# A change to a kernel

A Trainium2 kernel in raw Bass. Each change is traced through the code before it is run; then its result is given, and at the end why.

## The inputs

From the reference program:

~~~python
D_MODEL = 1024
BATCH = 1
SEQ = 512
DEPTH = 2
GRID_W = 64
CTX_LEN = 256
HEAD_DIM = 64
N_Q_HEADS = 8
N_KV_HEADS = 2
GQA_GROUP = N_Q_HEADS // N_KV_HEADS
ATTN_WIDTH = N_Q_HEADS * HEAD_DIM
KV_WIDTH = N_KV_HEADS * HEAD_DIM
CONV_GROUPS = 4
CONV_WIDTH = CONV_GROUPS * 64
CONV_K = 3
FOURIER_GROUPS = 4
FOURIER_GROUP_DIM = 64
FOURIER_WIDTH = FOURIER_GROUPS * FOURIER_GROUP_DIM
N_BRANCHES = 3
D_FF = 4 * D_MODEL
Q_BLOCK = 128
ROPE_THETA = 10000.0
ROPE_HALF = HEAD_DIM // 2
EPS = 1e-6
N_MOD = 6
OFF_B = 0
OFF_C = OFF_B + CONV_WIDTH
OFF_X = OFF_C + CONV_WIDTH
OFF_F = OFF_X + CONV_WIDTH
OFF_Q = OFF_F + FOURIER_WIDTH
OFF_K = OFF_Q + ATTN_WIDTH
OFF_V = OFF_K + KV_WIDTH
OFF_G = OFF_V + KV_WIDTH
IN_WIDTH = OFF_G + N_BRANCHES * D_MODEL
N_EVEN = (DEPTH + 1) // 2
N_ODD = DEPTH // 2
CONF_WIDTH = D_MODEL // 2
CONF_KERNEL = 31
LRU_WIDTH = D_MODEL // 2
LRU_HEADS = 8
LRU_HEAD_DIM = LRU_WIDTH // LRU_HEADS
LRU_CONV = 4
LRU_C = 8.0
AB_OUT = CONF_WIDTH + LRU_WIDTH
def setup_inputs(seed=0):
    out = dict(first_inputs(seed))
    for name, value in second_inputs(seed + 1).items():
        if name != "x":
            out[name + "_2"] = value
    return out
def setup_inputs(seed=0):
    import zlib
    import numpy as np
    out = dict(_drawn_inputs(seed))
    spreads = {}
    factors = {'ctx': 2.874,
     'g_q': 8.0,
     'g_k': 8.0,
     'conf_ln_b_2': 3.896,
     'lru_b_a_2': 22.341,
     'lru_b_x_2': 8.0}
    for name, (base, spread) in spreads.items():
        noise = np.random.default_rng([zlib.crc32(name.encode()), seed]).standard_normal(out[name].shape)
        drawn = base * np.exp(spread * noise) if base else spread * noise
        out[name] = __import__('jax').numpy.asarray(drawn.astype(out[name].dtype))
    for name, factor in factors.items():
        out[name] = (out[name] * factor).astype(out[name].dtype)
    return out
~~~

## The kernel

This version passes the check below. Parts that the changes do not touch are left out, as marked.

~~~python
import itertools
from contextlib import ExitStack
import numpy as np
import concourse.bass as bass
from concourse import mybir
F32 = mybir.dt.float32
F32R = mybir.dt.float32r
ALU = mybir.AluOpType
ACT = mybir.ActivationFunctionType
AX_X = mybir.AxisListType.X
P = 128
D = 1024
KB = D // P
SEQ = 512
CTX = 256
DEPTH = 2
HEAD = 64
N_HEADS = 8
N_MOD = 6
FF = 4096
FF2 = 2816
EPS = 1e-6
R = 4
TILE = KB * P
LEAD = 3
FFN_GROUPS = ((0, 8), (8, 8), (16, 6))
FFN_TILES = sum(2 * n + KB for _, n in FFN_GROUPS)
KT_ALL = (SEQ + CTX) // P
Z_B, Z_C, Z_X, Z_F, Z_Q, Z_K = 0, 2, 4, 6, 8, 12
FIRST = 2 * KB
FIRST_AGAIN = {14: 4, 15: 5}
HALF_GROUPS = {(0, "ctx"): (0, 8, 16), (0, "main"): (1, 0, 0), (1, "main"): (1, 0, 0)}
MOD_STEPS = tuple((i, k, s) for i in range(N_MOD) for k in range(KB) for s in range(2 if i < 2 else 1))
MOD_AT = tuple(u for u in range(60) for _ in range(2 if u % 16 == 4 else 1))
MOD_BUFFERS = 3
assert len(MOD_STEPS) == len(MOD_AT)
def mod_last(i, k):
    return max(n for n, (a, b, _) in enumerate(MOD_STEPS) if (a, b) == (i, k))
FRONT = (Z_F, Z_F + 1, Z_K, Z_Q, "dft", Z_Q + 1, "mix", Z_Q + 2, Z_Q + 3,
         Z_C, Z_X, Z_B, Z_C + 1, Z_X + 1, Z_B + 1, Z_K + 1)
HEAD_BLOCKS = (Z_K, Z_Q, Z_Q + 1, Z_Q + 2, Z_Q + 3)
M_ORDER = (6, 7, 0, 1, 2, 3, 4, 5)
CONF_WIDTH = 31
QK_ORDER = (0, 4, 1, 5, 2, 6, 3, 7)
WARM, WARM_MIXED, WARM_POST = (4, 2, 8), (0, 2, 11), (2, 2, 11)
TAP_STEPS = 6
DVE_TAPS = (0,) + tuple(range(4 * TAP_STEPS + 1, CONF_WIDTH))
# ... lines 48 to 53 stand in the diff
def tap_at(b, j, i):
    return divmod((4 * b + j) * TAP_STEPS + i, 32)
def mix_tiles(stream):
    return 2 if stream == "main" else 1
def fill_tiles(layer, stream):
    of, g0, n = HALF_GROUPS[layer, stream]
    out = []
    for i in range(16):
        out.append(("gate", i))
        for g in range(g0 + n * i // 16, g0 + n * (i + 1) // 16):
            out += [("mod", 2 * g), ("mod", 2 * g + 1)]
        if i % 4 == 3:
            out.append(("branch", i // 4))
    return out
def vector_columns():
    cols, at = {}, 0
    for name, n in (
        ("c", 8), ("c_ctx", 8), ("b_mod0", 48), ("b_mod1", 48),
        ("g1_0", 8), ("g1_1", 8), ("g2_0", 8), ("g2_1", 8),
        ("w_conv0", 6), ("w_conv1", 6), ("gq0", 1), ("gq1", 1), ("gk0", 1), ("gk1", 1),
        ("pre_mix0", 8), ("pre_mix1", 8), ("post_mix0", 8), ("post_mix1", 8),
        ("pre_ffn0", 8), ("pre_ffn1", 8), ("post_ffn0", 8), ("post_ffn1", 8),
        ("ab_b", 16), ("conf_w", 31 * 4), ("conf_b", 4), ("ln_g", 4), ("ln_b", 4),
        ("lru_w", 16), ("lru_b", 4), ("lru_ba", 4), ("lru_bx", 4), ("lru_lam", 4),
        ("ml_b", 16), ("ml_bg", 1), ("head_g", 8),
    ):
        cols[name] = (at, n)
        at += n
    return cols, at
VCOL, N_VCOL = vector_columns()
def plan():
    steps, at = [], 0
    def add(kind, n, layer=0, stream="main"):
        nonlocal at
        steps.append((kind, layer, stream, at))
        at += n
    def block(layer, stream):
        if (layer, stream) == (0, "main"):
            add("norm1", 0, layer, stream)
            add("roots", 0, 1, "ctx")
        add("front", 15 + mix_tiles(stream), layer, stream)
        add("attn", len(fill_tiles(layer, stream)), layer, stream)
        add("merge", 12, layer, stream)
        add("w_o", 8, layer, stream)
        if (layer, stream) == (0, "ctx"):
            add("x_roots", 0)
        add("norm2", 0, layer, stream)
        add("ff", 64, layer, stream)
    add("mod", FIRST)
    add("norm1", 0, 0, "ctx")
    block(0, "ctx")
    block(0, "main")
    add("kv_norm1", 2, 1, "main")
    block(1, "main")
    add("pre_mix", 0, 0)
    add("ab", AB_TILES)
    add("mix_out", 8, 0)
    add("post_mix", 0, 0)
    add("pre_ffn", 0, 0)
    add("ffn", FFN_TILES, 0)
    add("post_ffn", 0, 0)
    add("ml_in", 10)
    add("mlstm", 15)
    add("mix_out", 8, 1)
    add("post_mix", 0, 1)
    add("pre_ffn", 0, 1)
    add("ffn", FFN_TILES, 1)
    add("post_ffn", 0, 1)
    return steps, at
def stream_tiles(w):
# ... lines 124 to 177 left out
    for kind, layer, stream, at in plan()[0]:
# ... lines 179 to 183 left out
        elif kind == "front":
            for block in FRONT:
                if block == "dft":
                    dft()
                elif block == "mix":
                    mix(SEQ if stream == "main" else CTX)
                else:
                    cols(w["w_in"][layer], block * P, 1)
# ... lines 192 to 294 left out
    def now(self, sem, more=0):
        n = self.n.get(id(sem), 0) + more
        if self.i is not None and id(sem) in self.per:
# ... lines 298 to 300 left out
    def next(self, sem, n=1):
# ... lines 302 to 312 left out
def build(nc, ws, vecs, mats, ropes, x_in, ctx_in, bv_in, out, upto=None):
# ... lines 314 to 317 left out
    with ExitStack() as stack:
        def sb(name, shape, dt=F32):
            return stack.enter_context(nc.sbuf_tensor(name, shape, dt))
        def sem(name):
            return stack.enter_context(nc.semaphore(name))
# ... lines 323 to 358 left out
        ring = stack.enter_context(nc.psum_tensor("ring", [P, R, SEQ], F32))
# ... lines 360 to 446 left out
        s_x = sem("residual_ready")
        s_conv = sem("conv_ready")
        s_gate = sem("lru_gates_ready")
        s_gread = sem("lru_gates_read")
        s_rec = sem("recurrent_input_ready")
        s_rec_hi = sem("recurrent_input_upper")
        s_rec_lo = sem("recurrent_input_lower")
        s_ci = sem("conv_input_ready")
        s_columns = [sem(f"conv_columns_loaded{b}") for b in range(4)]
        s_pe_taps = sem("taps_of_tensor_engine_done")
        s_gx = sem("gated_input_ready")
        s_dec = sem("decays_ready")
        s_dec_sq = sem("decays_squared")
        s_one_less = sem("one_less_square_ready")
        s_drive = sem("drive_root_ready")
        s_lru = sem("lru_out_ready")
        s_lru_hi = sem("lru_out_upper")
        s_lru_lo = sem("lru_out_lower")
        s_mean = sem("ln_mean_ready")
        s_cent = sem("ln_centred")
        s_ln_sq = sem("ln_squares_ready")
        s_ln_sum = sem("ln_square_sums_ready")
        s_conv_sum = sem("conv_blocks_added")
        s_ln_sq_sum = sem("ln_squares_added")
        s_ln_root = sem("ln_root_ready")
        s_ln_rstd = sem("ln_rstd_ready")
        s_ln_spread = sem("ln_rstd_spread")
        s_ln = sem("ln_scaled")
        s_conf_hi = sem("conformer_upper")
        s_conf_lo = sem("conformer_lower")
        s_mix_sq = sem("mixed_squares_ready")
        s_mix_sum = sem("mixed_squares_added")
        s_h_sq = sem("residual_squares_ready")
        s_h_sum = sem("residual_squares_added")
        s_h_spread = sem("deferred_rstd_spread")
        s_h_rstd = sem("deferred_rstd_ready")
        s_scaled = sem("first_tiles_scaled")
        s_v_first = sem("first_values_ready")
        s_act = sem("activated")
        s_lam = sem("decay_ready")
        s_row = sem("gate_rows_ready")
        s_col = sem("gate_columns_ready")
        s_row_at = [sem(f"row_at_all_partitions{i}") for i in range(2)]
        s_gated = sem("numerator_gated")
        s_diag = sem("diagonal_ready")
        s_thr = sem("threshold_ready")
        s_normed = sem("head_normed")
        s_qk_hi = sem("qk_upper_ready")
        s_prod = sem("weights_ready")
        s_prod_hi = sem("weights_upper_ready")
        s_den = sem("denominator_ready")
        s_den_sq = sem("denominator_squared")
        s_total = sem("head_total_ready")
        s_acc = sem("squares_summed")
        s_first_hi = sem("first_normed_block_upper")
        s_rstd = sem("rstd_ready")
        s_rspread = sem("rstd_spread")
        s_first_in = [sem(f"first_mod_weights_loaded{t}") for t in range(FIRST)]
        s_first = sem("first_mod_weights_multiplied")
        s_first_rows = sem("first_mod_rows_copied")
        s_first_cols = sem("first_mod_columns_ready")
        s_xc_sq = sem("ctx_squares_ready")
        s_first_shift = sem("first_shift_ready")
        s_x_sq = sem("x_squares_ready")
        s_x_added = sem("x_squares_added")
        s_x_sum = sem("x_squares_summed")
        s_x_root = sem("x_roots_ready")
        s_mod_cols = sem("mod_columns_ready")
        s_mod_in = [sem(f"mod_weights_loaded{i}") for i in range(MOD_BUFFERS)]
        s_mod_read = sem("mod_weights_used")
        s_chunk_sum = sem("mod_products_summed")
# ... lines 518 to 523 stand in the diff
        def x_of(stream):
            return x if stream == "main" else xc
        def first_row(i):
            return ring[:, 2 * i, 0:2 * P]
        def first_rows(i):
            return scr[:, 3 - i, CTX:]
        def two_blocks(buf, b):
            return buf[:, b:b + 2, :].rearrange("p a b -> p (a b)")
        def first_tile(t):
            if t < R:
                return raw[:, t, :]
            if t in FIRST_AGAIN:
                return first_tile(FIRST_AGAIN[t])
            if t < 2 * R:
                return two_blocks(x, 2 * (t - R))
            return two_blocks(z, 2 * (t - 2 * R))
        def first_columns(i):
            return bank[2 + i][:, 0:2 * KB].rearrange("p (j q s) -> p q j s", j=2, s=2)
        bias_rows, bias_columns = scr[0:8, 1, 0:P], bank[2][:, 2 * KB:2 * KB + 8]
        xc_squares = z[:, 12:16, :].rearrange("p a b -> p (a b)")
        x_total = z[:, 0:2, CTX:]
        def x_square(k):
            return x_total if k == 0 else z[:, 2 + 2 * (k % 2):4 + 2 * (k % 2), CTX:]
        def summed(kind, layer, stream):
            return kind in ("roots", "norm2", "post_mix", "post_ffn") or (kind, layer) == ("pre_mix", 0)
        def first_roots(stream):
            return small[:, 56:60] if stream == "main" else small[:, 60:64]
        first_main = first_roots("main")
        CTX_BLOCKS = {**{56 + k: (k,) for k in range(6)}, 62: (6, 7)}
        CTX_LOWS = {**{57 + k: (k,) for k in range(5)}, 62: (5, 6), 63: (7,)}
        def ctx_normed(k):
            return z[:, k // 2 % 2, k % 2 * CTX:(k % 2 + 1) * CTX]
        def ctx_shift(k):
            return mod[:, 1, k:k + 1, 1:2].rearrange("p a b -> p (a b)")
        CTX_K, ctx_k_square = Z_B, z[:, Z_B + 1, :CTX]
        def summed_at(kind, layer, stream):
            return 0 if (kind, layer, stream) == ("roots", 0, "ctx") else 2
        root_cols, rstd_cols = small[:, 48:52], small[:, 52:56]
        def halves(ap):
            return ap.rearrange("p (g m) -> p g m", g=2)
        def by_parity(ap):
            return ap.rearrange("p (m g) -> p g m", g=2)
        def gate_out(i):
            m, branch = M_ORDER[i // 2], i % 2
            return scr[:, m % 2, :] if branch else z[:, m, :]
        def attn_gate(m):
            return z[:, 12 + m if m < 4 else 4 + m, :]
        class Fill:
            def __init__(self, layer, stream, first, shares):
                self.first, self.T, self.layer, self.of = first, length(stream), layer, HALF_GROUPS[layer, stream][0]
                self.tiles = fill_tiles(layer, stream)
                self.places = 2 if stream == "main" else 4
                self.job, self.reader, self.columns = [], [], {}
                n = {"act": 0, "dve": 0}
                def job(by):
                    n[by] += 1
                    self.reader.append((by, n[by]))
                due = None
                for t, (kind, i) in enumerate(self.tiles):
                    if kind != "mod" or i % 2 == 0:
                        self.job.append(len(self.reader))
                        for _ in range(4 if kind == "branch" else 1):
                            job("dve" if kind == "branch" else "act")
                    else:
                        self.job.append(self.job[-1])
                    if due is not None and (kind == "gate" or t == len(self.tiles) - 1):
                        self.columns[t] = (due, len(self.reader))
                        job("dve")
# ... lines 592 to 597 left out
                total = sum(cost[kind] for kind, _ in self.tiles)
                self.ends, at = [0], 0
                for t, (kind, _) in enumerate(self.tiles):
# ... lines 601 to 686 left out
                turns = 0
            for u in range(turns * size, n):
                body(first + u, u, 0)
        def at(ap, block, off):
            if isinstance(off, int):
                return ap[:, block, :]
            return ap[:, bass.ds(off + block, 1), :].rearrange("p o n -> p (o n)")
        @block.sync
        def _(sp):
            sp.dma_start(vec[:, :], vecs).then_inc(s_vec, 16)
            for t in range(FIRST):
                if t in FIRST_AGAIN:
                    sp.wait_ge(s_first, FIRST_AGAIN[t] + 1)
                if t == FIRST - 2:
                    sp.dma_start(raw[:, 0, :], ws[FIRST]).then_inc(loaded[0], 16)
                sp.dma_start(first_tile(t), ws[t]).then_inc(s_first_in[t], 16)
                if t == R - 1:
                    sp.dma_start(mat[:, :], mats).then_inc(s_mat, 16)
                if t == 2 * R - 1:
                    sp.dma_start(xc[:, :, :], ctx_in.rearrange("(k p) t -> p k t", p=P)).then_inc(s_ctx, 16)
                    sp.dma_start(bias_rows, bv_in.rearrange("o (h p) -> (o h) p", p=P)).then_inc(s_bv, 16)
            for u in range(1, R):
                sp.dma_start(raw[:, u, :], ws[FIRST + u]).then_inc(loaded[u], 16)
            sp.wait_ge(s_first, FIRST)
            sp.dma_start(x[:, :, :], x_in.rearrange("(k p) t -> p k t", p=P)).then_inc(s_in, 16)
            def load(t, at_index, after):
                sp.wait_ge(w_ready, after)
                sp.dma_start(raw[:, t % R, :], at_index).then_inc(loaded[t % R], 16)
            def loads(a, b):
                with sp.Fori(0, (b - a) // R, 1) as i:
                    for u in range(R):
                        sp.wait_ge(w_ready, i * R + (a + u - R + 1))
                        sp.dma_start(raw[:, u, :], ws[bass.ds(i * R + (a + u), 1)].rearrange("o p n -> (o p) n"))\
                            .then_inc(loaded[u], 16)
            def mod_load(tile):
                if tile >= MOD_BUFFERS:
                    sp.wait_ge(s_mod_read, mod_last(*divmod(tile - MOD_BUFFERS, KB)) + 1)
                sp.dma_start(mod_weights(tile), ws[n_tiles + tile]).then_inc(s_mod_in[tile % MOD_BUFFERS], 16)
            def shifted_columns(b):
                sp.wait_ge(s_ci, b + 1)
                for s in range(4):
                    for j in range(4):
                        sp.dma_start(conv_columns(b)[32 * s:32 * s + 32, j, 1 + s:], z[32 * j:32 * j + 32, b, 0:SEQ - 1 - s])\
                            .then_inc(s_columns[b], 16)
            mid = -(-ff_main // R) * R
            end = mid + 64
            loads(FIRST + R, mid)
            for t in range(mid, end):
                load(t, ws[t], t - R + 1)
                for tile in range(N_MOD * KB):
                    before = MOD_AT[mod_last(*divmod(tile - MOD_BUFFERS, KB))] if tile >= MOD_BUFFERS else -LEAD - R
                    if t == max(mid, ff_main + before + LEAD + R):
                        mod_load(tile)
            last = n_tiles // R * R
            ab0 = ab_first // R * R
            ab1 = -(-(ab_first + AB_TILES + R) // R) * R
            loads(end, ab0)
            for t in range(ab0, ab1):
                n = t - ab_first
                if n == AB_GAP:
                    sp.wait_ge(w_ready, t - R + 1)
                    sp.sem_inc(loaded[t % R], 16)
                else:
                    if AB_TAPS <= n - R < AB_TILES:
                        sp.wait_ge(tile_done, t + 1)
                    load(t, ws[t], t - R + 1)
                if n in AB_COLUMNS:
                    shifted_columns(AB_COLUMNS.index(n))
# ... lines 755 to 764 stand in the diff
            def split(c, off=0):
                t = c + LEAD
                if isinstance(off, int) and t >= n_tiles:
                    return
                if isinstance(off, int) and t in raw_tiles:
                    act.wait_ge(w_hi_ready, t)
                    act.sem_inc(w_hi_ready, 1)
                    return
                act.wait_ge(loaded[t % R], off * (16 // R) + 16 * ((t - FIRST) // R + 1))
                act.wait_ge(tile_done, off + (t + 1))
                nc.scalar.activation(w_hi[:, t % R, :], raw[:, t % R, :], ACT.Copy).then_inc(w_hi_ready, 1)
            def done(c, off=0):
                act.wait_ge(tile_done, off + (c + 1 + R))
            def begun(at_tile):
                act.wait_ge(post, at_tile + R)
            def squares(src, n, T, residual=False):
                for k in range(n):
                    if residual:
                        act.wait_ge(s_x, C.next(s_x))
                    if k >= 2:
                        act.wait_ge(ss_ready, C.next(ss_ready))
                    nc.scalar.activation(scr[:, k % 2, :T], src(k), ACT.Square).then_inc(sq_ready, 1)
                act.wait_ge(ss_ready, C.next(ss_ready, min(n, 2)))
            def root(ps, T, count):
                nc.scalar.activation(scr[:, 2, :T], ps[:, :T], ACT.Sqrt, bias=eps[:, 0:1], scale=1.0 / count)\
                    .then_inc(root_ready, 1)
            def upper(n, src, dst, bias=None, then=None, first=hi_ready):
                for k in range(n):
                    if k == 4 and then:
                        then()
                    act.wait_ge(t_ready, C.next(t_ready))
                    made = hi_ready if k else first
                    if bias is None:
                        nc.scalar.activation(dst(k), src(k), ACT.Copy).then_inc(made, 1)
                    else:
                        nc.scalar.activation(dst(k), src(k), ACT.Identity, bias=bias(k)).then_inc(made, 1)
            def column_roots(T, cols=root_cols):
                n = T // P
                nc.scalar.activation(cols[:, 0:n].rearrange("p (a b) -> p a b", b=1), banks[:, 0:n, 0:1], ACT.Sqrt,
                                     bias=eps[:, 0:1], scale=1.0 / D).then_inc(root_ready, 1)
            def root_table():
                nc.scalar.activation(unused_root[:, :], eps[:, 0:1], ACT.Sqrt)
            def gain_norm(first, is_summed):
                begun(first)
                if is_summed:
                    act.wait_ge(ss_ready, C.next(ss_ready))
                else:
                    squares(lambda k: x[:, k, :], KB, SEQ, residual=True)
                column_roots(SEQ)
                upper(KB, lambda k: scr[:, k % 4, :], lambda k: h_hi[:, k, :], first=s_first_hi)
            def post_norm(first, mixed):
                if not mixed:
                    root_table()
                act.wait_ge(ss_ready, C.next(ss_ready))
                column_roots(SEQ)
                if mixed:
                    split(first)
            def biased(c, off, o, func, column):
                nc.scalar.activation(o, ring[:, c % R, :], func, bias=column).then_inc(evac, 1)
            def col(name, i, off):
                at0 = VCOL[name][0] + i
                return vec[:, at0:at0 + 1] if isinstance(off, int) else vec[:, bass.ds(off + at0, 1)]
            def ab(first):
                def tile(n, o, func, bias, scale=1.0):
                    c = first + n
                    split(c)
                    done(c)
                    nc.scalar.activation(o, ring[:, c % R, :], func, bias=bias, scale=scale).then_inc(post, 1)
# ... lines 833 to 891 left out
                decays()
                value(9, 2)
                powers()
                gate(10, 2)
                power_squares()
                value(11, 3)
                gate(12, 3)
                act.wait_ge(s_one_less, 4)
                tile(13, z[:, 12, :], ACT.Gelu_apprx_tanh, v("ab_b", 8))
                for b in range(1, 4):
                    tile(AB_GELU + b, z[:, 12 + b, :], ACT.Gelu_apprx_tanh, v("ab_b", 8 + b))
                tap_tile(17)
                drive_roots()
                tap_tile(18)
                lru_upper(0)
                lru_upper(1)
                lru_upper(2)
                tap_tile(19)
                lru_upper(3)
                tap_tile(20)
                for b in range(4):
                    act.wait_ge(s_cent, b + 1)
                    nc.scalar.activation(scr[:, b, :], z[:, 4 + b, :], ACT.Square).then_inc(s_ln_sq, 1)
                split(first + AB_TILES)
                act.wait_ge(s_ln_sum, 1)
                nc.scalar.activation(root_cols, bank[1][:, 0:4], ACT.Sqrt, bias=eps[:, 0:1], scale=1.0 / (4 * P))\
                    .then_inc(s_ln_root, 1)
                nc.scalar.activation(unused_root[:, :], eps[:, 0:1], ACT.Silu)
                for b in range(4):
                    act.wait_ge(s_ln, b + 1)
                    nc.scalar.activation(y_hi[:, b, :], z[:, 4 + b, :], ACT.Silu, bias=v("ln_b", b)).then_inc(act_own, 1)
                    C.next(act_own)
                    nc.scalar.activation(z[:, 4 + b, :], z[:, 4 + b, :], ACT.Silu, bias=v("ln_b", b)).then_inc(s_conf_hi, 1)
            def mix_out(layer, first):
                for u in range(KB):
                    c = first + u
                    if layer or u:
                        split(c)
                    if u == KB - 1:
                        root_table()
                    done(c)
                    if 3 <= u < KB - 1:
                        act.wait_ge(s_mix_sum, 6 * layer + u - 2)
                    nc.scalar.activation(square_at(u, 0, KB - 1), ring[:, c % R, :], ACT.Square).then_inc(s_mix_sq, 1)
                    nc.scalar.activation(z[:, u, :], ring[:, c % R, :], ACT.Copy).then_inc(evac, 1)
            def residual_square(i, k):
                if k >= 3:
                    act.wait_ge(s_h_sum, 7 * i + k - 2)
                nc.scalar.activation(square_at(k, 0), x[:, k, :], ACT.Square).then_inc(s_h_sq, 1)
            def residual_parts(i, first, gain):
                begun(first)
                for k in range(KB):
                    act.wait_ge(s_x, C.next(s_x))
                    nc.scalar.activation(h_hi[:, k, :], x[:, k, :], ACT.Copy, scale=v(gain, k))\
                        .then_inc(hi_ready if k else s_first_hi, 1)
                    if k < 3:
                        residual_square(i, k)
                residual_square(i, 3)
                residual_square(i, 4)
                for u in range(4):
                    c = first + u
                    split(c + 1)
                    done(c)
                    nc.scalar.activation(first_raw(u), ring[:, c % R, :], ACT.Copy).then_inc(post, 1)
                    if u < 3:
                        residual_square(i, 5 + u)
                act.wait_ge(ss_ready, C.next(ss_ready))
                column_roots(SEQ)
# ... lines 960 to 965 stand in the diff
                split(first + 6)
                for m in range(2):
                    act.wait_ge(s_scaled, scaled_before[i] + m + 1)
                    nc.scalar.activation(scr[:, m, :], scr[:, m, :], ACT.Silu).then_inc(evac, 1)
                for u in range(4, FFN_TILES):
                    c = first + u
                    pos, n = (u % 24, 8) if u < 48 else (u - 48, 6)
                    if u > 6:
                        split(c)
                    if pos >= 2 * n or pos % 2:
                        continue
                    act.wait_ge(post, c + 1 + R)
                    g = scr[:, pos // 2 % 2, :]
                    nc.scalar.activation(g, g, ACT.Silu).then_inc(evac, 1)
            def query_key_parts(h, first=0, last=4):
                b, lo0 = 4 * (h % 2), h % 2 * HEAD
                s, other = slice(lo0, lo0 + HEAD), slice(HEAD - lo0, P - lo0)
                q, k = z[s, h // 2, :], z[s, 4 + h // 2, :]
                parts = ((kv[s, b, :], q, 1.0), (kv[other, b, :], q, 1.0),
                         (kv[s, b + 2, :], k, HEAD ** -0.5), (kv[0:HEAD, b + 3, :], k, HEAD ** -0.5))
                for o, src, scale in parts[first:last]:
                    nc.scalar.activation(o, src, ACT.Copy, scale=scale).then_inc(s_qk_hi, 1)
            def exponentials(h, n):
                act.wait_ge(s_diag, C.next(s_diag))
                j = n * P
                a_col, e = small[:, n * 8 + h:n * 8 + h + 1], scr[:, n % 2, :]
                nc.scalar.activation(e[:, j:j + P], e[:, j:j + P], ACT.Exp, bias=a_col).then_inc(s_exp, 1)
                if n < 3:
                    nc.scalar.activation(e[:, j + P:], row_of(h)[:, j + P:], ACT.Exp, bias=a_col)\
                        .then_inc(s_exp, 1)
            def row_sent(h):
                if h == 7:
                    act.wait_ge(s_gated, 1)
                act.dma_start(row_of(h), row[0][h:h + 1, :].unsqueeze(1).to_broadcast([1, P, SEQ])).then_inc(s_row_at[h % 2], 16)
            def threshold_sent(h):
                if h:
                    act.wait_ge(s_den, h)
                act.dma_start(thr_row, row[1][h:h + 1, :]).then_inc(s_thr, 16)
            def ml_in(first):
                i = deferred("ml_in", 1)
                split(first)
                residual_parts(i, first, "pre_mix1")
                act.wait_ge(s_h_spread, i + 1)
                nc.scalar.activation(h_rstd, bank[0][:, :], ACT.Copy).then_inc(s_h_rstd, 1)
                split(first + 5)
                f_rows = slice(32, 40)
                rows = [scr[f_rows, n, :] for n in range(2)]
                def biased(u):
                    if u < 4:
                        act.wait_ge(s_scaled, scaled_before[i] + u + 1)
                    else:
                        act.wait_ge(post, first + u + 1 + R)
                    o = projected(u)
                    column = v("ml_bg") if u == 0 else v("ml_b", QK_ORDER[u - 1]) if u < 9 else v_bias[:, 0:1]
                    nc.scalar.activation(o, o, ACT.Identity, bias=column).then_inc(s_v_first if u == 9 else act_own, 1)
                    if u < 9:
                        C.next(act_own)
                def parts(k):
                    upper(1, lambda _: renormed(k), lambda _: y_hi[:, k, :])
                biased(0)
                biased(1)
                act.wait_ge(act_own, C.now(act_own) - 1)
                step(nc.scalar.activation(rows[1], rows[0], ACT.Abs))
                step(nc.scalar.activation(rows[1], rows[1], ACT.Exp, scale=-1.0))
                nc.scalar.activation(rows[1], rows[1], ACT.Ln, bias=mat[f_rows, 0:1]).then_inc(s_act, 1)
                biased(2)
                act.wait_ge(act_own, C.now(act_own))
                query_key_parts(0)
# ... lines 1034 to 1211 left out
            def front(layer, stream, first):
                T, nf = length(stream), mix_tiles(stream)
                def z_tile(c, block):
                    split(c)
                    done(c)
                    nc.scalar.activation(z[:, block, :T], ring[:, c % R, :T], ACT.Copy).then_inc(evac, 1)
# ... lines 1218 to 1357 left out
            def ff(layer, stream, first):
# ... lines 1359 to 1369 left out
                for u in range(64):
# ... lines 1371 to 1377 left out
                    for k in CTX_BLOCKS.get(u, ()):
                        if k == 0:
                            done(first + 55)
                        upper(1, lambda _: ctx_normed(k), lambda _: h_hi[:, k, :CTX], lambda _: ctx_shift(k))
# ... lines 1382 to 1445 left out
        @block.tensor
        def _(pe):
# ... lines 1448 to 1489 left out
            def keep_warm(first, n):
                pe.wait_ge(post, first + 2)
                for _ in range(n):
# ... lines 1493 to 1982 left out
            def four_abreast(first):
                k0 = C.now(lo_ready)
                C.next(lo_ready, KB)
                def block(u, k):
# ... lines 1987 to 1996 left out
                for k in range(1, KB - 2):
                    pe.wait_ge(lo_ready, k0 + k + 1)
                    for u in range(4):
                        block(u, k)
                pe.wait_ge(lo_ready, k0 + KB)
                for u in range(4):
                    block(u, KB - 2)
                    block(u, KB - 1)
# ... lines 2005 to 2216 left out
        @block.vector
        def _(dve):
# ... lines 2219 to 2283 left out
            def normed_parts(T, src, gain_of, shift_of=None, kept=None, shift_made=None):
# ... lines 2285 to 2288 left out
                for k in range(KB + lag):
                    if k < KB:
# ... lines 2291 to 2294 left out
                        nc.vector.scalar_tensor_tensor(scr[:, k % 4, :T], src[:, k, :T], gain_of(k), rstd[:, :T],
# ... lines 2296 to 2344 left out
            def gains(layer, half, conditions=2):
                sc, g = (3 * half + 1) * KB, VCOL[f"g{half + 1}_{layer}"][0]
# ... lines 2347 to 2365 left out
            def head_normed(n, T, main, block=None):
                b = z[:, HEAD_BLOCKS[n] if block is None else block, :T]
# ... lines 2368 to 2374 left out
            def key_parts(stream, block=Z_K):
# ... lines 2376 to 2378 left out
                step(nc.vector.tensor_copy(y_hi[:, 0, :T], z[:, block, :T]))
                step(nc.vector.tensor_tensor(y_lo[:, 0, :T], z[:, block, :T], f(y_hi[:, 0, :T]), ALU.subtract))
# ... lines 2381 to 2626 left out
                    step(nc.vector.tensor_tensor(o.rearrange("p (q j) s -> p q j s", j=2), turned_sums(i)[:, :, :, 0:n],
                                                 bias.rearrange("p (q j o) -> p q j o", j=2, o=1)
                                                 .to_broadcast([P, 4, 2, n]), ALU.add))
                if i in (1, 4):
                    gains(1, i // 3, n)
            def ff(layer, stream, first):
                T = length(stream)
                def mod_step(u):
                    for n in range(len(MOD_STEPS)):
                        if MOD_AT[n] == u:
                            i, k, s = MOD_STEPS[n]
                            tile = i * KB + k
                            if s == 0:
                                dve.wait_ge(s_mod_in[tile % MOD_BUFFERS], 16 * (tile // MOD_BUFFERS + 1))
                            o, c_col = mod_products(i, s), c_act[:, s * KB + k:s * KB + k + 1]
                            if k == 0:
                                ins = nc.vector.tensor_scalar(o, mod_weights(tile), c_col, None, ALU.mult)
                            else:
                                dve.wait_ge(s_mod_read, n - 1 if i < 2 else n)
                                ins = nc.vector.scalar_tensor_tensor(o, mod_weights(tile), c_col, o, ALU.mult, ALU.add)
                            ins.then_inc(s_mod_read, 1)
                    for i in range(N_MOD):
                        if i < LATE_SUMS and u - 2 in [a for a in range(64) if i in summed_after(a)]:
                            mod_added(i)
                    if u == 50:
                        dve.wait_ge(root_ready, C.now(root_ready))
                        nc.vector.reciprocal(rstd_cols[:, :CTX // P], first_roots("ctx")[:, :CTX // P]).then_inc(s_rstd, 1)
                        C.next(s_rstd)
                    if u == 56:
                        dve.wait_ge(s_rspread, C.next(s_rspread))
                    blocks, lows = CTX_BLOCKS.get(u, ()), CTX_LOWS.get(u, ())
                    for n in range(2):
                        for k in blocks[n:n + 1]:
                            ctx_block(k)
                        for k in lows[n:n + 1]:
                            ctx_low(k)
                def ctx_block(k):
                    if k >= 4:
                        dve.wait_ge(lo_ready, C.now(lo_ready))
                    issue(nc.vector.scalar_tensor_tensor(ctx_normed(k), xc[:, k, :], gain[:, 1, 0, 1, k:k + 1],
                                                         bank[0][:, :CTX], ALU.mult, ALU.mult), t_ready)
                def ctx_low(k):
                    dve.wait_ge(hi_ready, C.next(hi_ready))
                    issue(nc.vector.scalar_tensor_tensor(h_lo[:, k, :CTX], ctx_normed(k), ctx_shift(k), f(h_hi[:, k, :CTX]),
                                                         ALU.add, ALU.subtract), lo_ready)
                def body(c, u, off, between=None):
                    m = u % 16
                    lower_w(c, off)
                    if between:
                        between()
                    if m < KB:
                        dve.wait_ge(evac, C.next(evac))
                        step(nc.vector.tensor_tensor(z[:, m % 2, :T], scr[:, m % 2, :T], scr[:, m % 2, :T], ALU.mult))
                        step(nc.vector.tensor_copy(y_hi[:, m, :T], z[:, m % 2, :T]))
                        step(nc.vector.tensor_tensor(y_lo[:, m, :T], z[:, m % 2, :T], f(y_hi[:, m, :T]),
                                                ALU.subtract), post)
                    else:
                        if m == 2 * KB - 1:
                            squares_done()
                        o = residual(c, m - KB, off, 0, layer, stream, 5)
                        if m == 2 * KB - 1:
                            last_squares(o, T)
                        else:
                            add_squares(o, T, start=m == KB)
                if (layer, stream) == (0, "main"):
                    for u in range(64):
                        body(first + u, u, 0, lambda: mod_step(u))
                else:
# ... lines 2695 to 2706 stand in the diff
                dve.wait_ge(s_x, C.now(s_x))
            def mix_out(layer, first):
                for u in range(KB):
                    if layer or u:
                        lower_w(first + u)
                    dve.wait_ge(evac, C.next(evac))
                    posted()
                    if 1 <= u < KB - 1:
                        dve.wait_ge(s_mix_sq, KB * layer + u + 1)
                        if u > 1:
                            dve.wait_ge(s_mix_sum, 6 * layer + u - 1)
                        nc.vector.tensor_tensor(scr[:, 2, :], scr[:, 2, :], square_at(u, 0), ALU.add).then_inc(s_mix_sum, 1)
            def passed(n, first):
                def body(c, u, off):
                    lower_w(c, off)
                    dve.wait_ge(evac, C.next(evac))
                    posted()
                grouped(dve, n, first, body, C, {evac: R, post: R})
            def ab(first):
                def lower_tile(n):
                    lower_w(first + n)
                def recurrent(b):
                    dve.wait_ge(post, first + b + 1 + R)
                    o = xv[:, b, :]
                    for back in range(4):
                        w_col = v("lru_w", 4 * (3 - back) + b)
                        if back == 0:
                            ins = nc.vector.tensor_scalar(o, z[:, 8 + b, :], w_col, v("lru_b", b), ALU.mult, ALU.add)
                        else:
                            ins = nc.vector.scalar_tensor_tensor(o[:, back:], z[:, 8 + b, 0:SEQ - back], w_col,
                                                                 o[:, back:], ALU.mult, ALU.add)
                        if back < 3:
                            step(ins)
                        else:
                            ins.then_inc(s_rec, 1)
                def recurrent_lower(b):
                    dve.wait_ge(s_rec_hi, b + 1)
                    nc.vector.tensor_tensor(y_lo[:, 4 + b, :], xv[:, b, :], f(y_hi[:, 4 + b, :]), ALU.subtract)\
                        .then_inc(s_rec_lo, 1)
                def conv_input(b):
                    dve.wait_ge(post, first + AB_GATE_TILE[b] + 1 + R)
                    nc.vector.scalar_tensor_tensor(z[:, b, :], z[:, 4 + b, :], 1.0, z[:, b, :], ALU.add, ALU.mult)\
                        .then_inc(s_ci, 1)
                written = {}
                def taps(b, start, stop):
                    o = z[:, 4 + b, :]
                    for n in range(start, stop):
                        back = DVE_TAPS[n]
                        w_col = v("conf_w", 4 * (CONF_WIDTH - 1 - back) + b)
                        if n == 0:
                            dve.wait_ge(s_ci, b + 1)
                            ins = nc.vector.tensor_scalar(o, z[:, b, :], w_col, v("conf_b", b), ALU.mult, ALU.add)
                        else:
                            dve.wait_ge(dve_own, written[b])
                            ins = nc.vector.scalar_tensor_tensor(o[:, back:], z[:, b, 0:SEQ - back], w_col, o[:, back:],
                                                                 ALU.mult, ALU.add)
                        written[b] = issue(ins)
                def gated_inputs():
                    for b in range(4):
                        dve.wait_ge(s_gread, 2 * b + 2)
                        nc.vector.scalar_tensor_tensor(xv[:, b, :], scr[:, b, :], 1.0, xv[:, b, :], ALU.add, ALU.mult)\
                            .then_inc(s_gx, 1)
                def one_less_squares():
                    for b in range(4):
                        dve.wait_ge(s_dec_sq, b + 1)
                        nc.vector.scalar_tensor_tensor(scr[:, b, :], scr[:, b, :], 1.0, z[:, 12 + b, :], ALU.add, ALU.mult)\
                            .then_inc(s_one_less, 1)
                def drive(b):
# ... lines 2775 to 2896 left out
            def residual_parts(i, first, mixed, gain):
# ... lines 2898 to 2903 left out
                for k in range(KB + 1):
# ... lines 2905 to 2913 left out
                    if k < KB:
                        dve.wait_ge(dve_own, scaled)
                        nc.vector.tensor_tensor(x[:, k, :], x[:, k, :], z[:, k, :], ALU.add).then_inc(s_x, 1)
                        C.next(s_x)
# ... lines 2918 to 3247 left out
~~~

## The check

Each version is built for the chip and then run in the instruction-level simulator with its race detector on. The run must end, and the outputs must be finite and agree with the reference within bounds. A version can fail by a data race, a semaphore race, a deadlock, NaN or inf, wrong values, a read of memory that it has not written, or a refusal by the build. The simulator fills memory that was never written with NaN and refuses most reads of bytes that still belong to an earlier tile.

## Change 1, to the kernel above

~~~diff
--- before.py
+++ after.py
@@ -48,6 +48,7 @@
 PAD = 16
 FF_SQUARES = 7
 LATE_SUMS = 4
+ADDED_IN_DRAM = 5
 AB_GATE_TILE = (5, 7, 10, 12)
 AB_LRU, AB_GELU, AB_GAP, AB_TAPS, AB_TILES = 8, 13, 17, 18, 21
 AB_COLUMNS = (12, 14, 17, 19)
@@ -518,6 +519,9 @@
         s_strip_sum = sem("mod_products_summed_on_strips")
         s_strip_rows = sem("mod_strip_rows_copied")
         s_out = sem("stored")
+        s_residual_out = sem("residual_stored")
+        s_added_out = sem("last_blocks_added_to_residual")
+        s_last_scaled = sem("last_blocks_scaled")
         block = stack.enter_context(nc.Block())
         def length(stream):
             return SEQ if stream == "main" else CTX
@@ -755,10 +759,17 @@
             loads(ab1, last)
             for t in range(last, n_tiles):
                 load(t, ws[t], t - R + 1)
-            for k in range(KB):
-                sp.wait_ge(s_x, 3 * KB + k + 1)
+            for k in range(ADDED_IN_DRAM, KB):
+                sp.wait_ge(s_x, 3 * KB + k - ADDED_IN_DRAM + 1)
                 sp.dma_start(out[k * P:(k + 1) * P, :], x[:, k, :]).then_inc(s_out, 16)
-            sp.wait_ge(s_out, 16 * KB)
+            sp.wait_ge(s_out, 16 * (KB - ADDED_IN_DRAM))
+            sp.wait_ge(s_added_out, 16 * ADDED_IN_DRAM)
+        @block.gpsimd
+        def _(pool):
+            pool.wait_ge(s_residual_out, 16)
+            for k in range(ADDED_IN_DRAM):
+                pool.wait_ge(s_last_scaled, k + 1)
+                pool.dma_start(out[k * P:(k + 1) * P, :], z[:, k, :], accum_op=ALU.add).then_inc(s_added_out, 16)
         @block.scalar
         def _(act):
             C = Counts()
@@ -960,6 +971,10 @@
             def ffn(layer, first):
                 i = deferred("ffn", layer)
                 residual_parts(i, first, f"pre_ffn{layer}")
+                if layer:
+                    n = ADDED_IN_DRAM
+                    act.dma_start(out[0:n * P, :].rearrange("(k p) t -> p k t", p=P), x[:, 0:n, :])\
+                        .then_inc(s_residual_out, 16)
                 split(first + 5)
                 act.wait_ge(s_h_spread, i + 1)
                 nc.scalar.activation(h_rstd, bank[0][:, :], ACT.Copy).then_inc(s_h_rstd, 1)
@@ -2695,12 +2710,15 @@
                     grouped(dve, 64, first, body, C, {evac: KB, dve_own: 4 * KB - 3, post: 2 * KB}, size=16)
             def post_norm(gain_of):
                 column_rstd(SEQ)
-                for k in range(KB + 1):
+                for k in range(ADDED_IN_DRAM):
+                    nc.vector.scalar_tensor_tensor(z[:, k, :], z[:, k, :], gain_of(k), ring[:, 0, :],
+                                                   ALU.mult, ALU.mult).then_inc(s_last_scaled, 1)
+                for k in range(ADDED_IN_DRAM, KB + 1):
                     if k < KB:
                         nc.vector.scalar_tensor_tensor(z[:, k, :], z[:, k, :], gain_of(k), ring[:, 0, :],
                                                        ALU.mult, ALU.mult).then_inc(dve_own, 1)
                         C.next(dve_own)
-                    if k:
+                    if k > ADDED_IN_DRAM:
                         dve.wait_ge(dve_own, C.now(dve_own) - (1 if k < KB else 0))
                         nc.vector.tensor_tensor(x[:, k - 1, :], x[:, k - 1, :], z[:, k - 1, :], ALU.add).then_inc(s_x, 1)
                         C.next(s_x)
~~~

### Trace

1. The diff, hunk by hunk.
 - Constant `ADDED_IN_DRAM = 5`.
 - Three semaphores: `s_residual_out`, `s_added_out`, `s_last_scaled`.
 - Sync tail: stores from `x` only for k = 5, 6, 7, with new `s_x` thresholds. The end waits become `s_out` 48 and `s_added_out` 80.
 - New `@block.gpsimd` program: five accumulating DMAs from `z[:, k, :]` into rows k*128..k*128+127 of `out`.
 - Scalar `ffn(1)`: one DMA of `x[:, 0:5, :]` into `out[0:640, :]`.
 - Vector `post_norm`: blocks 0..4 are only scaled in `z`, incrementing `s_last_scaled`. Blocks 5..7 are scaled and added into `x` as before.

2. Sync thresholds. Is 3*KB still the count of `s_x` before the last norm? Vector `residual_parts` adds `x[:, k, :] + z[:, k, :]` with `.then_inc(s_x, 1)` for eight k. It belongs to ffn 0, ml_in and ffn 1, the three users of `deferred` shown on the scalar side, so 24 increments. The old final adds gave 25..32 against the old wait `3 * KB + k + 1`. This also shows that the vector `post_norm` runs once: a second call would have shifted these numbers. Now k = 5 is stored at 24 + 0 + 1 = 25, k = 6 at 26 and k = 7 at 27.

3. Vector loop, `range(5, 9)`.
 - k = 5: scale block 5, increment `dve_own`, no add since `k > 5` is false.
 - k = 6: scale block 6, wait for `dve_own` at now-1, which covers the scale of block 5, then add block 5 and bring `s_x` to 25.
 - k = 7: scale 7, wait for scale 6, add 6, `s_x` 26.
 - k = 8: no scale, wait for `C.now(dve_own)`, add 7, `s_x` 27.
 
 The closing `dve.wait_ge(s_x, C.now(s_x))` uses the same counter, advanced three times, so it asks for 27 and gets it. The blocks 0..4 do not increment `dve_own` and do not call `C.next(dve_own)`, so that counter stays consistent.

4. New scale instructions on the Vector engine. Operands are `z[:, k, :]`, a gain column and `ring[:, 0, :]`: the same shapes and the same single PSUM tensor as before, written in place at identical addresses. `column_rstd(SEQ)` still precedes the first one. The neighbours touch different z blocks, so no same-engine read-after-write exists among k = 0..4. The first use of `z[:, 0, :]` stands in the same place as before, so its producer ordering is unchanged.

5. Early residual store. Could the scalar queue send x before the adds finish? Scalar `residual_parts` executes `act.wait_ge(s_x, C.next(s_x))` for all eight k, here values 17..24, before reaching the DMA. These are waits on Vector completion increments, and they stand ahead of the DMA on the issuing sequencer. The data for blocks 0..4 is therefore final before issue.

6. Could anything overwrite `x[:, 0:5, :]` while that DMA reads? The old kernel needed all of x intact until the final add, so nothing between `residual_parts` and `post_norm` may write it. The only later writer was the final add. That add now touches k = 5..7 only, disjoint from 0..4.
 The scalar engine's own remaining accesses to x, `residual_square(i, 5 + u)` and its like, are reads and come before the DMA. No write-after-read conflict remains.

7. DMA shapes. The destination `out[0:640, :]` rearranged as "(k p) t -> p k t" with p = 128 has k = 5, t = 512. The source is [128, 5, 512]. On the SBUF side dim 0 is the partition and the later dims stay in the partition. Elements are named once, runs are 2 KiB, and 640 descriptors are spread over sixteen engines, far below 65,535. The old stores moved x to `out` on a hardware-generated queue, where a cast is not allowed, so their dtypes match.

8. DRAM ordering. Can an accumulate read `out` before the residual lands? `pool.wait_ge(s_residual_out, 16)` precedes all five. The only increment is the full 16 of one DMA, and the Trainium skill (DMA: Bandwidth & Descriptors) says the full count means all data landed, and that an accumulate reads its destination and later writes it, so this wait is necessary. It is present.
 The five accumulates cover rows 0..127, 128..255, 256..383, 384..511 and 512..639. They are disjoint from each other and from the sync stores at 640..1023. Several in flight together therefore lose nothing.

9. Source ordering of the accumulates. For k = 0 the wait is `s_last_scaled` 1, for k = 2 it is 3, for k = 4 it is 5. Only the Vector engine increments it, once per block in queue order, and that engine is strict FIFO, so value k+1 means block k is scaled. Later Vector instructions write z blocks 5..7 only. The read is ordered after its writer and before nothing that overwrites it.

10. Is the accumulating DMA legal? The same skill page ties accumulate during DMA to the GpSimd-issued queue, and this one is issued by `pool`. It touches SBUF and DRAM, not PSUM. Each row has 512 elements, below the stated 2048-element limit of the inline adder. Declarations of z's dtype are left out; z takes copies and products throughout as plain fp32, with `f(...)` applied only to the split parts, so no mismatch is visible. The sum is the same x + z in fp32.

11. Semaphore sharing. `s_added_out` is incremented by five possibly overlapping DMAs, but its only wait is for 80 = 16*5, the total. `s_out` likewise waits for 48 = 16*3, the total. No intermediate wait could be met by another DMA's partial increments. Three more semaphores join a list whose printed part is near a hundred; the left-out declarations prevent an exact total.

12. Progress. Pool waits on the scalar DMA, which is issued early in ffn 1 and depends on nothing from Pool, then on Vector scales that depend on nothing from Pool. Sync waits at the end only. No cycle forms. Contention of descriptor writing with the Vector engine costs time, not correctness.

13. Weighing. The arithmetic of `s_x`, the buffer lifetimes and the DRAM order all hold. The riskiest access is the accumulate onto `out`, closed by `pool.wait_ge(s_residual_out, 16)` together with `pool.wait_ge(s_last_scaled, k + 1)`. Residual doubt lies in omitted declarations and the builder's handling of the new queue. The forecast is a pass.

Verdict before the run: it passes the check (chance of passing: 88 in 100).

### Result

The version passed the check. It also gave the right result on a Trainium2 chip.

## Why change 1 passed

A near version failed with a semaphore race:

~~~text
SemaphoreRace: SP (I-574) increments semaphore 245:stored from 80 to 96 and is not ordered after Pool (I-25199)'s wait for it >= 80, which can be met by Pool (I-584) (incremented it to 16), Pool (I-586) (incremented it to 32), Pool (I-588) (incremented it to 48), Pool (I-590) (incremented it to 64), Pool (I-592) (incremented it to 80) and also by Pool (I-586) (incremented it to 32), Pool (I-588) (incremented it to 48), Pool (I-590) (incremented it to 64), Pool (I-592) (incremented it to 80) and this update: on hardware the wait may pass after either.
~~~

From that version to this one:

~~~diff
--- before.py
+++ after.py
@@ -521,4 +521,5 @@
         s_out = sem("stored")
         s_residual_out = sem("residual_stored")
+        s_added_out = sem("last_blocks_added_to_residual")
         s_last_scaled = sem("last_blocks_scaled")
         block = stack.enter_context(nc.Block())
@@ -762,5 +763,6 @@
                 sp.wait_ge(s_x, 3 * KB + k - ADDED_IN_DRAM + 1)
                 sp.dma_start(out[k * P:(k + 1) * P, :], x[:, k, :]).then_inc(s_out, 16)
-            sp.wait_ge(s_out, 16 * KB)
+            sp.wait_ge(s_out, 16 * (KB - ADDED_IN_DRAM))
+            sp.wait_ge(s_added_out, 16 * ADDED_IN_DRAM)
         @block.gpsimd
         def _(pool):
@@ -768,5 +770,5 @@
             for k in range(ADDED_IN_DRAM):
                 pool.wait_ge(s_last_scaled, k + 1)
-                pool.dma_start(out[k * P:(k + 1) * P, :], z[:, k, :], accum_op=ALU.add).then_inc(s_out, 16)
+                pool.dma_start(out[k * P:(k + 1) * P, :], z[:, k, :], accum_op=ALU.add).then_inc(s_added_out, 16)
         @block.scalar
         def _(act):
~~~

The easiest place to break was completion counting, because three queues now write `out`: the scalar store of the residual, counted on `s_residual_out`, the SP stores and the Pool accumulates. The SP stores count on `s_out` and are waited for with `sp.wait_ge(s_out, 16 * (KB - ADDED_IN_DRAM))`, 48. The five Pool accumulates count on `s_added_out`, waited for at 80.

In the near version both used `s_out`. Five Pool DMAs bring it to 80, and the message reports a Pool wait for >= 80 (I-25199) that an SP store (I-574, 80 to 96) could also help to meet. That wait could then pass with a Pool DMA still incomplete. No printed line holds such a Pool wait; it is likely added by the builder at the end of the Pool program. The deciding rule comes from the message: a wait must not be one that an increment it did not count can help to meet, unless that increment is ordered after the wait or after the increments that the wait counted. The DMA page says the same of DMAs in flight that share a semaphore. `.then_inc(s_added_out, 16)` keeps SP increments out of Pool's count.

The data order holds as well. The scalar store of `x[:, 0:n, :]` follows eight waits on `s_x`. `pool.wait_ge(s_residual_out, 16)` makes it land before any accumulate reads `out`, and `pool.wait_ge(s_last_scaled, k + 1)` orders each `z` block. The SP stores touch rows 640 to 1023, the accumulates rows 0 to 639.

The trace in hindsight. The forecast was right. Steps 8, 9 and 11 decided it: the residual store before the accumulates, the scales before their reads, and separate semaphores with waits for full totals.

Step 11 is incomplete: it looks only at printed waits. In the near version the only printed wait on `s_out` was `16 * KB`, 128, also a full total, yet the message names a Pool wait for 80. The test in step 11 alone would have passed that version; what protects this one is one issuing queue per completion semaphore.

Steps 10 and 11 left open the dtype of `z` and the total of semaphores, both in left-out lines, and step 13 the handling of the Pool queue. The simulator pass and the right result on the chip settle these for this version.

To carry over. When a change moves some output DMAs to the GpSimd queue, check that those DMAs count on a semaphore of their own, even if the only printed wait is for the grand total, and that an accumulating DMA waits for the full count of the store it adds onto.
